# A change to a kernel

A Trainium2 kernel in Tile. Each change is traced through the code before it is run; then its result is given, and at the end why.

## The inputs

From the reference program:

~~~python
D_MODEL = 1024
BATCH = 1
SEQ = 256
DEPTH = 2
GRID_W = 64
CTX_LEN = 256
HEAD_DIM = 64
ATTN_WIDTH = D_MODEL // 2
N_HEADS = ATTN_WIDTH // HEAD_DIM
KV_HEADS = N_HEADS // 4
Q_PER_KV = N_HEADS // KV_HEADS
KV_WIDTH = KV_HEADS * HEAD_DIM
WINDOW = 128
ATTN_BLOCK = WINDOW
ATTN_SCALE = HEAD_DIM ** -0.5
ROPE_BASE = 10000.0
ROPE_PAIRS = HEAD_DIM // 4
SSM_WIDTH = D_MODEL // 4
SSM_GROUP = 16
SSM_GROUPS = SSM_WIDTH // SSM_GROUP
SSM_STATE = 64
LOG_DT_MIN = math.log(1e-3)
LOG_DT_MAX = math.log(1e-1)
CONV_WIDTH = D_MODEL // 4
CONV_K = 3
MIX_WIDTH = ATTN_WIDTH + SSM_WIDTH + CONV_WIDTH
Q_END = ATTN_WIDTH
K_END = Q_END + KV_WIDTH
V_END = K_END + KV_WIDTH
U_END = V_END + SSM_WIDTH
GB_END = U_END + CONV_WIDTH
GC_END = GB_END + CONV_WIDTH
IN_COLS = GC_END + CONV_WIDTH
SPLITS = (Q_END, K_END, V_END, U_END, GB_END, GC_END)
D_FF = ((8 * D_MODEL // 3 + 127) // 128) * 128
MACARON = 0.5
N_MOD = 9
EPS = 1e-6
NEG_INF = -1e30
~~~

The reference program's inputs, by name, type and shape:

~~~text
x: float32 [1, 256, 1024]
c: float32 [1, 1024]
ctx: float32 [1, 256, 1024]
c_ctx: float32 [1024]
w_ada: float32 [2, 1024, 9216]
b_ada: float32 [2, 9216]
norm_pre: float32 [2, 3, 1024]
norm_post: float32 [2, 3, 1024]
ffn_w_gate: float32 [2, 2, 1024, 2816]
ffn_w_up: float32 [2, 2, 1024, 2816]
ffn_w_down: float32 [2, 2, 2816, 1024]
w_in: float32 [2, 1024, 1792]
w_out: float32 [2, 1024, 1024]
attn_sink: float32 [2, 8]
ssm_lambda_re: float32 [2, 2, 16, 64]
ssm_lambda_im: float32 [2, 2, 16, 64]
ssm_log_step: float32 [2, 2, 16]
ssm_b_re: float32 [2, 2, 16, 64, 16]
ssm_b_im: float32 [2, 2, 16, 64, 16]
ssm_c_re: float32 [2, 2, 16, 16, 64]
ssm_c_im: float32 [2, 2, 16, 16, 64]
ssm_d: float32 [2, 256]
ssm_w_glu: float32 [2, 256, 256]
ssm_b_glu: float32 [2, 256]
conv_w: float32 [2, 3, 256]
~~~

## The kernel

This version passes the check below. Parts that the changes do not touch are left out, as marked.

~~~python
import math
from contextlib import ExitStack, contextmanager
import concourse.bass as bass
import concourse.tile as tile
from concourse import mybir
from concourse._compat import with_exitstack
F32 = mybir.dt.float32
F32R = mybir.dt.float32r
BF16 = mybir.dt.bfloat16
I32 = mybir.dt.int32
AF = mybir.ActivationFunctionType
OP = mybir.AluOpType
AX = mybir.AxisListType
PSUM = bass.MemoryType.PSUM
ENG = mybir.EngineType
NOSYNC = mybir.DependencyInfo(mybir.DependencyClass.NoSync, mybir.DependencyReason.DATA)
DRAM = bass.MemoryType.DRAM
D = 1024
KD = 8
NF = 22
NL = 2
SEQ = 256
CTX = 256
T = 512
EPS = 1e-6
SCALE = 64 ** -0.5
CH = 8
FGROUPS = (tuple(range(0, 5)), tuple(range(5, 10)), tuple(range(10, 15)), tuple(range(15, 22)))
RF = -27.0 / 1024
MAGIC_ROUND = 12582912.0
RAW = 4
WB = 6
FIRST = 3
SKEW_IN = 4
SLOTS = 39
ORDERED = (ENG.DVE, ENG.Activation, ENG.Pool, ENG.SP)
PO = (0, 1)
PI = (0, 1)
IP = ((), ())
KPAIRS = ((4, 5), (0, 1), (2, 6), (7, 3))
LP = (0, 1)
LT = 4
QSPLIT = (True, False)
PROG = (
    "q1 t10 u t10 U v t8 s0 t12 t8 t9 q0 q3 t11 k t12 s1 S2 w2 t9 t13 t11 t13 o0 S0 S5 T2 b0 q2 o1 V2 T5 w1 S1 b1 "
    "T0 w0 V5 S8 V0 T1 S11 e000 e050 e040 S3 T8 e210 e250 e100 e150 e140 V1 e110 e010 V8 w3 g S4 T11 e220 e120 e260 "
    "e060 e020 e340 e320 e160 e360 e270 e070 e170 w4 T3 V11 w5 T4 e370 e350 e300 e200 e130 e030 y10 e400 e240 y00 "
    "e330 S6 e310 e440 e470 e430 e410 e420 e450 V3 y30 e460 S7 e230 e550 y20 e500 T6 w7 e570 w6 e510 y40 e630 e660 "
    "e750 e540 e520 S10 e720 e740 e650 T7 e560 e760 e770 e700 S9 V6 e640 e730 e620 V4 e741 e610 e600 e771 e711 T9 "
    "e710 e670 e530 e611 y50 e751 V7 T10 e721 e361 y60 e621 e541 e701 y70 e651 e761 x0 z W1 V10 V9 e551 e601 e671 z "
    "e571 e631 e521 e731 e511 e561 e461 e661 e371 e641 e421 e201 y61 e241 W0 e341 e411 e531 e441 e301 e221 e431 "
    "e401 e451 e311 e471 e501 e331 z e131 e321 e121 e351 e251 e271 y71 e231 e261 e001 e211 y41 y51 z e161 e011 e151 "
    "e101 y31 e171 y21 e111 e141 y11 e021 e051 e071 e031 e041 e061 y01 x1",
    "t10 t8 S0 u t10 U S1 s0 r r t9 r r t8 r t12 v t12 t9 T0 S3 s1 S2 t11 T1 t11 V0 t13 t13 r r S4 r o0 S5 T2 S6 V1 "
    "o1 b0 r T4 V2 T3 V4 r b1 T5 S7 V5 r V3 T6 e001 e105 r e104 e011 e004 e100 r T7 e005 e002 e014 e101 e000 e012 g "
    "V7 r V6 e016 e006 e013 e017 e007 e015 e003 e107 e010 x0 e115 e102 e103 e114 e106 e112 e111 e117 e116 e113 e110 "
    "x1",
)
QP = ()
LPF = 4
TORD = (ENG.Activation, ENG.DVE)
UD = ((1, 0),)
UP = (1, 3, 5, 7)
KORD = (0, 4, 1, 5, 2, 6, 3, 7)
DTA = (5.1, 7.0, 6.64)
YB = (2.2, 2.9, 12.6)
YP = (45.0, 8.0, 4.12, 5.43, 8.37, 8.88, 12.75)
YS = ((6.42, 1.34, 4.28, 18.82, 6.31, 3.09, 0.29, 3.43, 7.65), (6.0, 2.0, 4.0, 16.0, 16.0, 4.0, 2.0, 4.0, 8.0))
YA = (1.0, 5.0, 0.1)
ND = 3
NDL = 2
FD = 1
class Trunk:
    def __init__(self, ctx, tc, a, out):
        self.tc, self.nc, self.a, self.out = tc, tc.nc, a, out
        self.n = 0
        self.streams = []
        self.pause = False
        P = lambda name, bufs, **k: ctx.enter_context(tc.tile_pool(name=name, bufs=bufs, **k))
        self.const = P("const", 1)
        self.slots = P("slots", SLOTS)
        self.small = P("small", 2)
        self.wpool = P("w", WB)
        self.mm = P("mm", 6, space=PSUM)
        self.ms = P("ms", 2, space=PSUM)
        self.dram = P("dram", 1, space=DRAM)
    def nm(self, s):
        self.n += 1
        return f"{s}_{self.n}"
    def slot(self, s="s", dt=F32, shape=(128, 512)):
        return self.slots.tile(list(shape), dt, name=self.nm(s), tag="s")
    def ps(self, s="p"):
        return self.mm.tile([128, 512], F32, name=self.nm(s), tag="mm")
    def pm(self, s="m"):
        return self.ms.tile([128, 512], F32, name=self.nm(s), tag="ms")
    def cst(self, name, shape, dt=F32):
        return self.const.tile(list(shape), dt, name=name)
    def tiny(self, s, w, dt=F32):
        return self.small.tile([128, w], dt, name=self.nm(s), tag=f"t_{s}_{w}_{dt}")
    def carve(self, s, w, dt=F32):
        if not self.scratch:
            t = self.slot("scr")
            self.scratch = [t[:, i * w:(i + 1) * w] for i in range(512 // w)]
        t = self.scratch.pop()
        return t if dt == F32 else t.bitcast(dt)
    def wraw(self, src, cols=1024):
        w = self.wpool.tile([128, 1024], F32, name=self.nm("wr"), tag="wr", bufs=RAW)
        self.nc.sync.dma_start(w[:, :cols], src)
        return w
    def wsplit(self, src, cols=1024, pool=False):
        nc = self.nc
        w = self.wraw(src, cols)
        h = self.wpool.tile([128, 1024], F32R, name=self.nm("wh"), tag="wh")
        nc.scalar.activation(h[:, :cols], w[:, :cols], AF.Copy)
        lo = self.wpool.tile([128, 1024], F32R, name=self.nm("wl"), tag="wl")
        eng = nc.gpsimd if pool else nc.vector
        eng.tensor_tensor(lo[:, :cols], w[:, :cols], h.bitcast(F32)[:, :cols], op=OP.subtract)
        return h, lo
    def split(self, x, lo, hi, pool=False):
        nc = self.nc
        xh = self.slot("xh", F32R)
        nc.scalar.activation(xh[:, lo:hi], x[:, lo:hi], AF.Copy)
        xl = self.slot("xl", F32R)
        (nc.gpsimd if pool else nc.vector).tensor_tensor(xl[:, lo:hi], x[:, lo:hi], xh.bitcast(F32)[:, lo:hi], op=OP.subtract)
        return xh, xl
    def mm3(self, p, w, acts, lo, hi, ks=None, start=True, stop=True, o=None):
        nc = self.nc
        o = lo if o is None else o
        po = p[:, o:o + hi - lo]
        wh, wl = w
        last = len(acts) - 1
        for i, (xh, xl) in enumerate(acts):
            k = ks[i] if ks else i
            c = slice(k * 128, k * 128 + 128)
            mm = lambda a_, x_, st, sp: nc.tensor.matmul(po, a_[:, c], x_[:, lo:hi], start=st, stop=sp,
                                                         skip_group_check=True)
            mm(wh, xh, start and i == 0, False)
            mm(wh, xl, False, False)
            mm(wl, xh, False, stop and i == last)
            self.tick(3 * (hi - lo) / 2370)
    def side(self, *gens, low=False):
        q = [list(gens), 0.0, 0.0, low]
        self.streams.append(q)
        return q
    def advance(self, q):
        while q[0]:
            try:
                q[2] = next(q[0][0])
                q[1] = 0.0
                return
            except StopIteration:
                q[0].pop(0)
        if q in self.streams:
            self.streams.remove(q)
    def tick(self, dt):
        for q in list(self.streams):
            if self.pause and q[3]:
                continue
            q[1] += dt
            if q[1] >= q[2]:
                self.advance(q)
    def drain(self, q):
        while q[0]:
            self.advance(q)
# ... lines 165 to 212 left out
    def conditioning(self):
        for s in range(2):
            self.nc.sync.dma_start(self.sb[:, s], self.a["cvec"][s:s + 1, :].to_broadcast([128, D]))
            self.nc.scalar.activation(self.sb[:, s], self.sb[:, s], AF.Silu)
    def ada_dot(self, w, l, m, b, s):
        self.nc.vector.scalar_tensor_tensor(self.junk, w, 1.0, self.sb[:, s], op0=OP.mult, op1=OP.mult,
                                            accum_out=self.mod[l][:, m, b, s:s + 1])
    def ada_end(self, l, m, bs, src=None):
# ... lines 221 to 223 left out
        mod = self.mod[l][:, m, bs]
        col = lambda x: x[:, bs, None].to_broadcast([128, n, 2])
        o = self.gs[l][s_][:, bs] if m % 3 == 1 else mod
        mod = mod if src is None else src
# ... lines 228 to 238 left out
    def ada(self, l, m, dt):
        first = 1 if l == NL - 1 and m >= 5 else 0
        if first:
            self.nc.gpsimd.memset(self.mod[l][:, m], 0.0)
        for b in range(KD):
            w = self.wraw(self.a["w_ada"][l, m, b])
            for s in range(first, 2):
                self.ada_dot(w, l, m, b, s)
            yield dt
        self.ada_end(l, m, slice(0, KD))
        yield 0.1
    def rstd_bcast(self, parts, lo, hi):
        nc = self.nc
        nb = (hi - lo) // 128
        p = parts if not isinstance(parts, tuple) else self.colsum(None, parts[0], lo, hi, True, False)
        if isinstance(parts, tuple):
            self.colsum(p, parts[1], lo, hi, False, True)
        v = self.tiny("v", 4)[:, :nb]
        nc.vector.tensor_scalar(v, p[:, :nb], 1.0 / (D * RF), EPS, op0=OP.mult, op1=OP.add)
# ... lines 258 to 294 left out
        return rb, (p[:, :256], p[:, 256:], rb[:, 256:])
    def colsum(self, p, t, lo, hi, first, last):
        p = p or self.pm("ss")
        for b in range((hi - lo) // 128):
            self.nc.tensor.matmul(p[:, b:b + 1], t[:, lo + b * 128:lo + (b + 1) * 128], self.rf[:, 0:1],
                                  start=first and b == 0, stop=last, skip_group_check=True)
        return p
    def square_acc(self, acc, src, n, lo, hi, last, sq):
        nc = self.nc
        if n == 0:
            nc.scalar.activation(acc[:, lo:hi], src[:, lo:hi], AF.Square)
        elif n == KD - 1:
            nc.scalar.activation(last[:, lo:hi], src[:, lo:hi], AF.Square)
        else:
            nc.scalar.activation(sq, src[:, lo:hi], AF.Square)
            nc.vector.tensor_tensor(acc[:, lo:hi], acc[:, lo:hi], sq, op=OP.add)
# ... lines 311 to 327 left out
    def newH(self):
        return [(self.slot("hh", F32R), self.slot("hl", F32R)) for _ in range(KD)]
# ... lines 330 to 361 left out
    def rows(self):
        nc = self.nc
        l = NL - 1
        for i in range(2):
            p = self.pm("pr")
            nc.tensor.matmul(p[:KD, :128], self.pv[l][i + 1][:, :, 1], self.ident, start=True, stop=True)
            t = self.slots.tile([128, 512], F32, name=self.nm("bt"), tag="bt", bufs=2)[:KD, :128]
            nc.scalar.activation(t, p[:KD, :128], AF.Copy)
            dr = self.dram.tile([KD, 128], F32, name=self.nm("pvr"))
# ... lines 371 to 390 left out
    def tail(self, t, y, i, U=None):
# ... lines 392 to 430 left out
    def mmr(self, p, act, w, t, o, start, stop):
        c = slice(CTX + t * 128, CTX + t * 128 + 128)
        (xh, xl), (wh, wl) = act, w
        mm = lambda x_, a_, st, sp: self.nc.tensor.matmul(p, x_[:, c], a_[:, o:o + 512], start=st, stop=sp,
                                                          skip_group_check=True)
        mm(xh, wh, start, False)
        mm(xl, wh, False, False)
        mm(xh, wl, False, stop)
    def ffn_last(self, U, pend):
        nc, a = self.nc, self.a
# ... lines 441 to 443 left out
        def glu(f, p):
            G[f] = self.slot("xh", F32R), self.slot("xl", F32R)
            gh, gl = G[f]
            g = self.slot("g")[:, lo:]
            u = p[:, 256:]
            nc.scalar.activation(g, p[:, :256], AF.Silu)
            nc.vector.tensor_tensor(u, g, u, op=OP.mult)
            nc.scalar.activation(gh[:, lo:], u, AF.Copy)
            nc.vector.tensor_tensor(gl[:, lo:], u, gh.bitcast(F32)[:, lo:], op=OP.subtract)
        def weights(f):
            return [self.wsplit(a["wgu"][l, 1, i, f], pool=i in LP or f < LPF) for i in range(2)]
        def down(f, t, h):
            if not y:
                y.extend([self.ps("yr") for _ in range(2)] for _ in range(2))
            if f not in wd:
                wd[f] = self.wsplit(a["wdr"][f], pool=2 in LP)
            self.mmr(y[t][h], G[f], wd[f], t, h * 512, f == 0, f == NF - 1)
        W = []
        for f in range(2):
            for i, tag in enumerate(("wh", "wl")):
                w = self.wpool.tile([128, 1024], F32, name=self.nm("wf"), tag=tag)
# ... lines 465 to 480 left out
        H = self.newH()
# ... lines 482 to 503 left out
    def skewed(self, units, H, pend, done):
        W = {}
        for i, (span, q) in enumerate(pend):
            self.drain(q)
            lo, hi, s = span
            use = [n for n, u in enumerate(units) if s in u[1]]
            have = list(W)[-(WB // 2):] if i else []
            use = [n for n in have[::-1] if n in use] + [n for n in use if n not in have]
            first = use[:2]
            for n in first:
                if n not in have:
                    W[n] = units[n][0]()
            ps = [self.ps("sk") for _ in first]
            for k in range(KD):
# ... lines 518 to 522 left out
            for n in use[2:]:
                if n not in have:
                    W[n] = units[n][0]()
                p = self.ps("sk")
                for h, w in enumerate(W[n]):
                    self.mm3(p, w, H, lo, hi, None, h == 0, True, h * 256)
                done(n, p, span)
    def ffn(self, l, j, H, pend, nxt, order=None):
# ... lines 531 to 534 left out
        for gi, fs in enumerate(FGROUPS):
            G = {}
            def glu(f, pg, pu, lo, hi, late=False):
                if f not in G:
                    G[f] = self.slot("xh", F32R), self.slot("xl", F32R)
                gh, gl = G[f]
                g = (self.own("tbb1") if late else self.slot("g"))[:, lo:hi]
                nc.scalar.activation(g, pg, AF.Silu)
                nc.vector.tensor_tensor(pu, g, pu, op=OP.mult)
                nc.scalar.activation(gh[:, lo:hi], pu, AF.Copy)
                nc.vector.tensor_tensor(gl[:, lo:hi], pu, gh.bitcast(F32)[:, lo:hi], op=OP.subtract)
            def weights(f, pool=True):
                return [self.wsplit(a["wgu"][l, j, i, f], pool=pool and i in PI) for i in range(2)]
            def gate_up(f, ws, lo, hi, late=False):
                ps = [self.ps("pgu") for _ in range(2)]
                for p, w in zip(ps, ws):
                    self.mm3(p, w, H, lo, hi)
                glu(f, ps[0][:, lo:hi], ps[1][:, lo:hi], lo, hi, late)
            rest = fs
            if gi == 0 and not isinstance(pend, list):
                rest = fs[FIRST:]
                new = lambda s: self.wpool.tile([128, 1024], F32R, name=self.nm(s), tag=s)
# ... lines 557 to 567 left out
            elif gi == 0:
                rest = fs[SKEW_IN:]
                units = [(lambda f=f: weights(f), (0, 1)) for f in fs[:SKEW_IN]]
                self.skewed(units, H, pend, lambda n, p, span: glu(fs[n], p[:, :256], p[:, 256:], *span[:2]))
            if gi == 0:
                self.pause = False
            for f in rest:
                ws = weights(f, gi == 0 and f != fs[FIRST] * FD)
# ... lines 576 to 582 left out
            def evac(d, lo, hi, c=0):
                if gi == 0:
                    nc.scalar.activation(y[d][:, lo:hi], pd[d][:, lo:hi], AF.Copy)
                else:
                    nc.vector.tensor_tensor(y[d][:, lo:hi], y[d][:, lo:hi], pd[d][:, lo:hi], op=OP.add)
                if lastg:
                    self.square_acc(yacc, y[d], c, lo, hi, ysq, pd[d][:, lo:hi])
            def down(d):
                return self.wsplit(a["wd"][2 * l + j, d, :, fs[0] * 128:(fs[-1] + 1) * 128], n * 128,
                                   pool=lastg and d % 2 in PO)
            def downs(ds, lo, hi):
                for ks in (range(n - 1), range(n - 1, n)):
                    for d in ds:
                        if not ks.start:
                            if d not in wd:
                                wd[d] = down(d)
                            pd[d] = self.ps("pd")
                        self.mm3(pd[d], wd[d], acts[ks.start:ks.stop], lo, hi, ks, ks.start == 0, ks.stop == n)
            if not lastg:
                downs(range(ND), 0, T)
# ... lines 603 to 607 left out
            H2 = self.newH()
            yacc, ysq = (self.own("tvv", 2) for _ in range(2))
            for q in [q for q in self.streams if q[3]]:
                self.drain(q)
# ... lines 612 to 629 left out
    def own(self, tag, bufs=1):
        return self.slots.tile([128, 512], F32, name=self.nm(tag), tag=tag, bufs=bufs)
# ... lines 632 to 654 left out
    def ssm_params(self):
# ... lines 656 to 679 left out
        pw = self.wpool.tile([128, 1024], F32, name=self.nm("pw"), tag="wr", bufs=RAW)[:, :2 * 9 * w]
# ... lines 681 to 722 left out
        self.pw = [self.dram.tile([128, 512], F32, name=self.nm("pw")) for _ in range(2)]
# ... lines 724 to 728 left out
        for _ in range(2):
            v.tensor_tensor(self.m8, self.m8, self.m8, op=OP.mult)
        u8 = self.un
        for _ in range(3):
# ... lines 733 to 742 left out
        def like(x):
            if len(x.shape) == 3:
                return x.rearrange("p (a b) -> p a b", a=orr.shape[1])
            return x
# ... lines 747 to 753 left out
    def ssm_tables(self, l):
        nc, a, g = self.nc, self.a, self.nc.gpsimd
        dr = lambda s, n=1024: self.dram.tile([128, n], F32, name=self.nm(s))
        tb = self.own
        for gh in range(2):
            self.M[l, gh] = dr("M")
# ... lines 760 to 803 left out
        zd = self.dram.tile([256, 240], F32, name=self.nm("Z"))
        for gq in range(4):
            gs = slice(4 * gq, 4 * gq + 4)
            ws = slice(4 * gq, 4 * gq + 4)
            VV = []
# ... lines 809 to 893 left out
    def ssm_chunks1(self, u):
        nc = self.nc
        ut = []
        for half in range(2):
            t = self.wpool.tile([128, 1024], F32, name=self.nm("ut"), tag="wr", bufs=RAW)
# ... lines 899 to 911 left out
    def ssm_chunks2(self, ut):
        nc = self.nc
        U = []
# ... lines 915 to 927 left out
    def ssm_states(self, l, gh, U):
        nc = self.nc
        v = nc.vector
        E, pe = [], []
        for ri in range(2):
            w = self.wraw(self.W[l, gh, ri])
            p = self.ps("pe")
            for i in range(8):
                for d in range(2):
                    hf = slice(64 * d, 64 * d + 64)
                    nc.tensor.matmul(p[hf, i * 64:(i + 1) * 64], w[:, i * 128 + 64 * d:i * 128 + 64 * d + 64],
                                     U[8 * gh + i][:, 64 * d:64 * d + 64], start=True, stop=True,
                                     skip_group_check=True, tile_position=(0, 64 * d))
            e = self.own("tx", 2)
            nc.scalar.activation(e, p, AF.Copy)
            E.append(e)
            pe.append(p)
        R = []
        for i in range(3):
            r = self.own("tvv", 2) if i < 2 else self.own("tt")
            nc.sync.dma_start(r, self.R[l, gh, i])
            R.append(r)
        co, si, rho = R
        tt = [self.own("tw"), self.own("tz")]
        X = [self.own("tc"), self.own("tpw")]
        for i in range(2):
            nc.gpsimd.tensor_tensor(tt[i], E[1 - i], si, op=OP.mult)
        for i, o in enumerate((OP.add, OP.subtract)):
            v.tensor_tensor(pe[i], pe[i], co, op=OP.mult)
            v.tensor_tensor(X[i], pe[i], tt[i], op=o)
        Y = [self.own(f"tbb{i}") for i in range(2)]
        for i in range(2):
            v.tensor_tensor_scan(Y[i], rho, X[i], 0.0, op0=OP.mult, op1=OP.add)
        S = [self.slot("S") for _ in range(2)]
        z = lambda x: x.rearrange("p (g c) -> p g c", c=64)
        f, r = slice(0, 64), slice(64, 128)
        for i, o, tags in ((1, OP.add, ("tw", "tz")), (0, OP.subtract, ("tc", "tpw"))):
            tt = [self.own(t) for t in tags]
            nc.gpsimd.tensor_tensor(tt[1], Y[1 - i], si, op=OP.mult)
            v.tensor_tensor(tt[0], Y[i], co, op=OP.mult)
            s, t0, t1 = z(S[i]), z(tt[0]), z(tt[1])
            v.memset(s[f, :, 0:1], 0.0)
            v.memset(s[r, :, 31:32], 0.0)
            v.tensor_tensor(s[f, :, 1:64], t0[f, :, 0:63], t1[f, :, 0:63], op=o)
            v.tensor_tensor(s[r, :, 30::-1], t0[r, :, 0:31], t1[r, :, 0:31], op=o)
            v.tensor_tensor(s[r, :, 63:31:-1], t0[r, :, 31:63], t1[r, :, 31:63], op=o)
        return S
    def ssm_out(self, l, gh, U, S, lo):
        nc = self.nc
        cl = lo // CH
        n = 64 - cl
        m = self.wraw(self.M[l, gh])
        vt = [self.wraw(self.V[l, gh, ri]) for ri in range(2)]
        yt = self.wpool.tile([128, 1024], F32, name=self.nm("yt"), tag="wr", bufs=RAW)
        ng, r = 128 // n, 8 * n // 128
        p = self.ps("py")
        for k in range(r):
            for i in range(3):
                for q in range(ng):
                    g = q * r + k
                    u = S[i - 1][:, g * 64 + cl:g * 64 + 64] if i else U[8 * gh + g][:, cl:64]
                    nc.tensor.matmul(p[n * q:n * q + n, k * 128:k * 128 + 128], u,
                                     (vt[i - 1] if i else m)[:, g * 128:g * 128 + 128], start=i == 0, stop=i == 2,
                                     skip_group_check=True, tile_position=(0, n * q))
        o = yt[:, :128 * r].rearrange("p (j g h) -> p g j h", j=CH, g=r)
        pv = p[:, :128 * r].rearrange("p (g j h) -> p g j h", g=r, j=CH)
        nc.scalar.activation(o[:, :r // 2], pv[:, :r // 2], AF.Copy)
        nc.vector.tensor_copy(o[:, r // 2:], pv[:, r // 2:])
        return yt
    def ssm_back(self, yt, lo):
        nc = self.nc
        cl = lo // CH
        n = 64 - cl
        p = self.ps("pyt")
        pv = p.rearrange("p (c j) -> p c j", j=CH)
        for j in range(CH):
            for q in range(128 // n):
                c = slice(n * q, n * q + n)
                nc.tensor.matmul(pv[c, cl:, j], yt[c, j * n:j * n + n], self.ident[c, c], start=True, stop=True,
                                 skip_group_check=True, tile_position=(n * q, n * q))
        g = self.slot("gelu")[:, lo:]
        x = p[:, lo:]
        nc.scalar.activation(g, x, AF.Square, scale=math.sqrt(0.044715))
        nc.vector.scalar_tensor_tensor(g, g, 1.0, x, op0=OP.add, op1=OP.mult)
        nc.scalar.activation(g, g, AF.Tanh, scale=math.sqrt(2.0 / math.pi))
        nc.vector.scalar_tensor_tensor(g, g, 1.0, x, op0=OP.add, op1=OP.mult)
        return g
    def ssm_glu(self, l, G, cat, lo):
        nc = self.nc
        wg = self.slot("wglu")
        nc.sync.dma_start(wg, self.a["w_glu"][l])
        for half in range(2):
            p = self.ps("pglu")
            for k in range(2):
                nc.tensor.matmul(p[:, lo:], wg[:, k * 256 + half * 128:k * 256 + half * 128 + 128], G[k],
                                 start=k == 0, stop=k == 1)
            o = p[:, lo:]
            nc.scalar.activation(o, o, AF.Tanh, bias=self.misc[:, l, 16 + half:17 + half], scale=0.25)
            nc.vector.scalar_tensor_tensor(o, o, 1.0, G[half], op0=OP.add, op1=OP.mult)
            ch, cl = self.slot("xh", F32R), self.slot("xl", F32R)
            nc.scalar.activation(ch[:, lo:], o, AF.Copy, scale=0.25)
            nc.vector.scalar_tensor_tensor(cl[:, lo:], o, 0.25, ch.bitcast(F32)[:, lo:], op0=OP.mult, op1=OP.subtract)
            cat[6 + half] = ch, cl
    def attn_s(self, l, i, q, k, qt):
        nc = self.nc
        S = [self.ps("S") for _ in range(2)]
        for part in ((qt,) if qt is not None else (0, 1)):
            for ab in range(2):
                pr = slice(64 * ab, 64 * ab + 64)
                if qt is not None:
                    o, qo = S[ab], CTX + qt * 128
                else:
                    o, qo = S[ab][:, part * 256:part * 256 + 256], part * 128
                xy = ((0, 0), (1, 0), (0, 1)) if len(q) > 1 else ((0, 0),)
                for n, (x, y) in enumerate(xy):
                    nc.tensor.matmul(o, q[x][pr, qo:qo + 128], k[y][pr, :o.shape[1]], start=n == 0,
                                     stop=qt is None and n == len(xy) - 1, skip_group_check=True, tile_position=(64 * ab, 0))
        if qt is not None:
            c = 384 if qt == 0 else 256
            for ab in range(2):
                nc.tensor.matmul(S[ab][:, c:c + 128], self.identb, self.trib[:, qt], start=False, stop=True,
                                 skip_group_check=True)
        n = 1 if qt is not None else 2
        w = 512 // n
        mx = self.tiny("mx", 4)
        for ab in range(2):
            nc.vector.tensor_reduce(mx[:, n * ab:n * ab + n], S[ab].rearrange("p (n k) -> p n k", n=n), axis=AX.X,
                                    op=OP.max)
        sink = self.misc[:, l, 4 * i:4 * i + 2 * n] if n == 2 else self.misc[:, l, 4 * i:4 + 4 * i:2]
        cols = [slice(j, j + 1) for j in range(2 * n)]
        nm, es, sm = (self.tiny(t, 4) for t in ("nm", "es", "sm"))
        for c in cols:
            nc.vector.tensor_scalar(nm[:, c], mx[:, c], -SCALE, sink[:, c], op0=OP.mult, op1=OP.min)
        for c in cols:
            nc.vector.tensor_scalar(es[:, c], nm[:, c], sink[:, c], None, op0=OP.subtract)
        Pm = [self.slot("P") for _ in range(2)]
        part = lambda j: Pm[j // n][:, j % n * w:j % n * w + w]
        for j in range(2 * n):
            nc.scalar.activation(part(j), S[j // n][:, j % n * w:j % n * w + w], AF.Exp, bias=nm[:, j:j + 1],
                                 scale=SCALE, accum_out=sm[:, j:j + 1])
        nc.scalar.activation(es[:, :2 * n], es[:, :2 * n], AF.Exp)
        for c in cols:
            nc.vector.tensor_scalar(sm[:, c], sm[:, c], es[:, c], None, op0=OP.add)
        rd = self.tiny("rd", 4)[:, :2 * n]
        nc.vector.reciprocal(rd, sm[:, :2 * n])
        for j in range(2 * n):
            nc.scalar.activation(part(j), part(j), AF.Copy, scale=rd[:, j:j + 1])
        return Pm
    def attn_t(self, Pm, qt):
        nc = self.nc
        PT = []
        for ab in range(2):
            pt = self.pm("pt")
            for j in range(4):
                o = j if qt is not None else 2 * (j % 2) + j // 2
                nc.tensor.transpose(pt[:, o * 128:(o + 1) * 128], Pm[ab][:, j * 128:(j + 1) * 128], self.ident)
            t = self.slot("PT")
            if ab:
                nc.vector.tensor_copy(t, pt)
            else:
                nc.scalar.activation(t, pt, AF.Copy)
            PT.append(t)
        return PT
    def attn_pv(self, PT, vt, cat, i, qt):
        nc = self.nc
        O = self.ps("O")
        nk, w = (4, 128) if qt is not None else (2, 256)
        for kt in range(nk):
            for ab in range(2):
                pr = slice(64 * ab, 64 * ab + 64)
                nc.tensor.matmul(O[pr, :w], vt[:, kt * 128 + 64 * ab:kt * 128 + 64 * ab + 64],
                                 PT[ab][:, kt * w:(kt + 1) * w], start=kt == 0, stop=kt == nk - 1,
                                 skip_group_check=True, tile_position=(0, 64 * ab))
        ch, cl = cat[i]
        o = 0 if qt is None else CTX + qt * 128
        nc.scalar.activation(ch[:, o:o + w], O[:, :w], AF.Copy)
        nc.vector.tensor_tensor(cl[:, o:o + w], O[:, :w], ch.bitcast(F32)[:, o:o + w], op=OP.subtract)
    def mixer(self, l, H, pend, newH):
        nc, a = self.nc, self.a
        last = l == NL - 1
        both = self.spans
        lo = CTX if last else 0
        ev, cat = {}, {}
        def evac(t, p, lo, hi=T):
            if t not in ev:
                ev[t] = self.slot("wi")
            nc.scalar.activation(ev[t][:, lo:hi], p, AF.Copy)
        def rope(t):
            s = ev[t]
            sw = self.slot("sw")
            mask = [(i + 16) % 32 for i in range(32)]
            nc.vector.stream_shuffle(sw[:, 256:], s[:, 256:], mask)
            nc.gpsimd.tensor_tensor(sw[:, 256:], sw[:, 256:], self.ropec[:, 1], op=OP.mult)
            nc.gpsimd.tensor_tensor(s[:, 256:], s[:, 256:], self.ropec[:, 0], op=OP.mult)
            nc.gpsimd.tensor_tensor(s[:, 256:], s[:, 256:], sw[:, 256:], op=OP.add)
        pi = {}
        def tile_in(t):
            if t not in pi:
                pi[t] = self.ps("pw"), self.wsplit(a["w_in"][l, t], pool=t in IP[last])
                self.mm3(pi[t][0], pi[t][1], H[:4], lo, T, range(4), True, False)
                return
            p, w = pi.pop(t)
            self.mm3(p, w, H[4:], lo, T, range(4, 8), False, True)
            evac(t, p[:, lo:], lo)
            if t >= 12:
                conv(t - 12)
        def conv(h):
            z = ev[12 + h]
            cw = self.misc[:, l, 18 + 3 * h:21 + 3 * h]
            nc.gpsimd.tensor_tensor(z[:, lo:], z[:, lo:], ev[10 + h][:, lo:], op=OP.mult)
            o = self.slot("cv")
            nc.gpsimd.tensor_scalar(o[:, lo:], z[:, lo:], cw[:, 1:2], None, op0=OP.mult)
            for slo, shi, _ in (both[1:] if last else both):
                nc.vector.scalar_tensor_tensor(o[:, slo + 1:shi], z[:, slo:shi - 1], cw[:, 0:1], o[:, slo + 1:shi],
                                               op0=OP.mult, op1=OP.add)
                nc.vector.scalar_tensor_tensor(o[:, slo:shi - 1], z[:, slo + 1:shi], cw[:, 2:3], o[:, slo:shi - 1],
                                               op0=OP.mult, op1=OP.add)
            nc.gpsimd.tensor_tensor(o[:, lo:], o[:, lo:], ev[8 + h][:, lo:], op=OP.mult)
            cat[4 + h] = self.split(o, lo, T)
        units = [(lambda t=t: [self.wsplit(a["w_in"][l, t + i], pool=i in PI) for i in range(2)],
                  (1,) if last and t >= 4 else (0, 1)) for t in range(0, 8, 2)]
        def done(n, p, span):
            for h in range(2):
                t = 2 * n + h
                evac(t, p[:, h * 256:h * 256 + 256], span[0], span[1])
                if span[2] == 1 and (t == 2 or t >= 4):
                    rope(t)
        self.skewed(units, H, pend, done)
        u = [ev[0], ev[1]]
        U, ut, vt = [], [], self.slot("vt")
        def vtok():
            pv = self.pm("pvt")
            for tt in range(4):
                nc.tensor.transpose(pv[:, tt * 128:(tt + 1) * 128], ev[3][:, tt * 128:(tt + 1) * 128], self.ident)
            nc.scalar.activation(vt, pv, AF.Copy)
        S, yt, G = [], [], []
        for i in range(4):
            cat[i] = (self.slot("ch", F32R), self.slot("cl", F32R))
        if not last:
            y = [self.slot("y") for _ in range(KD)]
            yacc, ysq = self.slot("yacc"), self.slot("ysq")
        wo, po, ny, H2, out = {}, {}, ([], []), [], []
        def weight(d):
            wo[d] = self.wsplit(a["w_out"][l, d], pool=True)
        def part(d, k, s):
            lo, hi, _ = both[s]
            p, done = po.setdefault((d, s), ([], []))
            if not p:
                p.append(self.ps("po"))
            self.mm3(p[0], wo[d], [cat[k]], lo, hi, [k], not done, len(done) == KD - 1)
            done.append(k)
        def oevac(d, s):
            lo, hi, _ = both[s]
            p = po.pop((d, s))[0][0][:, lo:hi]
            nc.scalar.activation(y[d][:, lo:hi], p, AF.Copy)
            self.square_acc(yacc, y[d], len(ny[s]), lo, hi, ysq, p)
            ny[s].append(d)
        def bound(s):
            if not out:
                H2.extend(newH())
            g = self.boundary(y, (yacc, ysq), l, 1, both[s], (H2, l, 2))
            out.append((both[s], self.side(g) if s else [[g], 0.0, 0.0, False]))
            self.advance(out[s][1])
        qs, ks = {}, []
        def qsplit(i):
            qs[i] = self.split(ev[4 + i], lo, T, pool=i in QP)
        def ksplit():
            ks.extend(self.split(ev[2], 0, T))
        wr, yr, us, q = {}, {}, [], []
        def rows_out(t, h, k):
            i = [k in z for z in KPAIRS].index(True)
            if (h, i) not in wr:
                wr[h, i] = self.wsplit(a["w_outr"][h, i], pool=True)
            p, done = yr.setdefault((t, h), ([], []))
            if not p:
                p.append(self.ps("yr"))
            self.mmr(p[0], cat[k], wr[h, i], t, KPAIRS[i].index(k) * 512, not done, len(done) == KD - 1)
            done.append(k)
        def halves():
            return [us[d // 2][:, d % 2 * 256:d % 2 * 256 + 256] for d in range(KD)]
        def tail(t):
            if not us:
                us.extend(self.slot("u") for _ in range(KD // 2))
            q.append(self.tail(t, [yr[t, h][0][0] for h in range(2)], 0, halves()))
            for _ in range(2 - t):
                next(q[t])
        rows = self.rows() if last else None
        units = [(i, qt) for i in range(4) for qt in ((0, 1) if last else (0, 1, None))]
        P, PT = {}, {}
        def attn_s(n):
            i, qt = units[n]
            if not QSPLIT[last]:
                qs[i] = ev[4 + i],
            P[n] = self.attn_s(l, i, qs[i], ks if QSPLIT[last] else (ev[2],), qt)
        def early_out(n):
            if last:
                rows_out(n // 100, n // 10 % 10, n % 10)
            else:
                part(n // 100, n // 10 % 10, n % 10)
        steps = dict(
            t=tile_in, u=lambda n: ut.extend(self.ssm_chunks1(u)), U=lambda n: U.extend(self.ssm_chunks2(ut)),
            v=lambda n: vtok(), k=lambda n: ksplit(), q=qsplit,
            s=lambda n: S.append(self.ssm_states(l, n, U)), o=lambda n: yt.append(self.ssm_out(l, n, U, S[n], lo)),
            b=lambda n: G.append(self.ssm_back(yt[n], lo)), w=weight, r=lambda n: next(rows, None),
            g=lambda n: self.ssm_glu(l, G, cat, lo), e=early_out, x=tail if last else bound, S=attn_s,
            y=lambda n: oevac(n // 10, n % 10), z=lambda n: self.advance(out[0][1]), W=weight,
            T=lambda n: PT.update({n: self.attn_t(P.pop(n), units[n][1])}),
            V=lambda n: self.attn_pv(PT.pop(n), vt, cat, *units[n]))
        for step in PROG[last].split():
            steps[step[0]](int(step[1:] or 0))
        return (halves(), q) if last else (H2, out)
    @contextmanager
    def in_order(self, *engines):
        ins = self.nc.cur_bb.bb.instructions
        last = ins[-1]
        yield
        prev = {}
        for i in ins[next(k for k in reversed(range(len(ins))) if ins[k] is last) + 1:]:
            if i.engine in engines:
                if i.engine in prev:
                    self.tc.add_manual_dep(i, prev[i.engine], NOSYNC, reason="in_order")
                prev[i.engine] = i.name
    def first(self, H, ws):
        nc, a = self.nc, self.a
        g0, sh = self.gs[0][0], self.mod[0]
        cs = self.slot("cvp")
        nc.gpsimd.memset(cs[:, :256], 0.0)
        cv = cs[:, :256].rearrange("p (k s) -> p k s", k=KD)
        sel = cs[:, 256:258]
        nc.scalar.activation(self.cv, self.cv, AF.Silu)
        nc.vector.tensor_copy(cv[:, :, :2], self.cv)
        rows, xn = {}, {}
        def row(d, *ms):
            if d not in rows:
                rows[d] = self.ps("ad") if d < 2 else self.pm("ad")
            for m in ms or range(2):
                w = self.wraw(a["w_ada0"][d, m])
                for k in range(KD):
                    g = slice(k % 4 * 32, k % 4 * 32 + 32)
                    nc.tensor.matmul(rows[d][g, m * 128:m * 128 + 128], cv[:, k], w[:, k * 128:k * 128 + 128],
                                     start=k < 4, stop=k >= 4, skip_group_check=True, tile_position=(0, k % 4 * 32))
        acc = self.slot("xacc")
        for d in range(KD):
            sq = self.slot("xq") if d else acc
            nc.scalar.activation(sq, self.x[d], AF.Square)
            if d:
                nc.vector.tensor_tensor(acc, acc, sq, op=OP.add)
        row(0, 0)
        p = self.colsum(None, acc, 0, T, True, True)
        nc.vector.tensor_reduce(sel, self.ident.rearrange("p (i s) -> p s i", i=4)[:, :2], axis=AX.X, op=OP.add)
        nc.vector.tensor_copy(self.identb, self.ident)
        def copy(d):
            t = self.own("tx", 2)[:, :256]
            nc.scalar.activation(t, rows[d][:, :256], AF.Copy)
            rows[d] = rows[d], t
        def weights(lo, hi):
            for (h, l_), src in ws:
                w = self.slot("wr0")[:, :hi - lo]
                nc.sync.dma_start(w, src[:, lo:hi])
                nc.scalar.activation(h[:, lo:hi], w, AF.Copy)
                nc.gpsimd.tensor_tensor(l_[:, lo:hi], w, h.bitcast(F32)[:, lo:hi], op=OP.subtract)
        def norm(d):
            xn[d] = self.own(("tw", "tz", "tc")[d % 3])
            for lo, hi in ((0, CTX), (CTX, T)) if d == 0 else ((0, T),):
                nc.vector.tensor_tensor(xn[d][:, lo:hi], self.x[d][:, lo:hi], rb[:, lo:hi], op=OP.mult)
        def sums(d):
            p, t = rows.pop(d)
            o = p[:, None, 256:260]
            for m in range(2):
                nc.tensor.matmul(o[:, 0, 2 * m:2 * m + 2], t[:, m * 128:m * 128 + 128], sel, start=True, stop=True,
                                 skip_group_check=True)
            for m in (1, 0):
                self.ada_end(0, m, slice(d, d + 1), o[:, :, 2 * m:2 * m + 2])
        def out(d):
            xh, xl = H[d]
            h = self.slot("h32")
            for lo, hi, s in self.spans:
                g, b = g0[:, d, s:s + 1], sh[:, 0, d, s:s + 1]
                nc.scalar.activation(xh[:, lo:hi], xn[d][:, lo:hi], AF.Identity, bias=b, scale=g)
                nc.vector.tensor_scalar(h[:, lo:hi], xn[d][:, lo:hi], g, b, op0=OP.mult, op1=OP.add)
            nc.vector.tensor_tensor(xl, h, xh.bitcast(F32), op=OP.subtract)
        gen = self.rstd_bcast(p, 0, T)
        next(gen)
        row(0, 1)
        weights(0, 256)
        copy(0)
        bs = self.bada[:, :, 1::3]
        nc.vector.tensor_scalar(bs, bs, 1.0, None, op0=OP.add)
        sums(0)
        try:
            next(gen)
        except StopIteration as e:
            rb = e.value[0]
        norm(0)
        out(0)
        norm(1)
        row(1)
        copy(1)
        def between(d, n):
            if n == 1 and d < KD - 1:
                sums(d + 1)
                out(d + 1)
                if d < KD - 2:
                    norm(d + 2)
            if n == 4 and d < KD - 2:
                row(d + 2)
                copy(d + 2)
# ... lines 1335 to 1338 left out
        for d in range(KD):
            yield lambda n: between(d, n)
        self.conditioning()
    def run(self):
        self.setup()
        H = self.newH()
        pend = self.first
        self.pause = True
        for l in range(NL):
            last = l == NL - 1
            if l == 0:
                bg = [self.side(*[self.ada(0, m, DTA[0]) for m in (2, 3, 4, 5, 6, 7)], low=True),
                      self.side(self.ssm_params(), self.ssm_tables(0), low=True)]
            else:
                bg = [self.side(*[self.ada(1, m, DTA[2]) for m in (3, 4, 5, 6, 7, 8)], low=True)]
            H2, pend = self.ffn(l, 0, H, pend, (l, 1), self.spans[::-1] if last else None)
            for q in bg:
                self.drain(q)
            H3, pend = self.mixer(l, H2, pend, self.newH)
            if last:
                self.ffn_last(H3, pend)
            else:
# ... lines 1361 to 1366 left out
def trunk_kernel(ctx: ExitStack, tc: tile.TileContext, a, out):
    ctx.enter_context(tc.manual_schedule(engines={mybir.EngineType.PE}))
    Trunk(ctx, tc, a, out).run()
def _pack(i):
    import numpy as np
    f = lambda x: np.ascontiguousarray(np.asarray(x))
    i = {k: np.asarray(v) for k, v in i.items()}
    o = {}
# ... lines 1375 to 1393 left out
    at = w[:, :512].reshape(NL, 2, 4, 64, D).transpose(0, 2, 1, 3, 4).reshape(NL, 512, D)
# ... lines 1395 to 1399 left out
    sk = np.broadcast_to(sk[None, :, :, :, None], (128, NL, 4, 2, 2)).reshape(128, NL, 16)
    pp = lambda x: x.reshape(NL, 2, 128).transpose(2, 0, 1)
    cw = i["conv_w"].reshape(NL, 3, 2, 128).transpose(3, 0, 2, 1).reshape(128, NL, 6)
    o["misc"] = f(np.concatenate([sk, pp(i["ssm_b_glu"]), cw], axis=2))
    lay = lambda x: x.transpose(1, 3, 0, 2).reshape(128, NL * 16)
    ls = np.broadcast_to(i["ssm_log_step"][..., None], (NL, 2, 16, 64))
    o["ssm_par"] = f(np.stack([lay(i["ssm_lambda_re"]), lay(i["ssm_lambda_im"]), lay(ls)], axis=1))
# ... lines 1407 to 1414 left out
    o["k_mask16"] = f(np.tile(np.eye(32, 16, dtype=np.float32), (4, 1)))
# ... lines 1416 to 1431 left out
def build(arrays):
    import concourse.bacc as _bacc
    nc = _bacc.Bacc("TRN2", target_bir_lowering=False, num_devices=1)
    a = {k: nc.dram_tensor(f"in_{k}_dram", v.shape, mybir.dt.from_np(v.dtype), kind="ExternalInput").ap()
         for k, v in arrays.items()}
    out = nc.dram_tensor("out_0_dram", (2, 128, D), F32, kind="ExternalOutput").ap()
    with tile.TileContext(nc, schedule_with_timeline_sim=True) as tc:
        trunk_kernel(tc, a, out)
    return nc
def kernel(**inputs):
    import numpy as _np
    from concourse.bass_utils import run_bass_kernel_spmd as _run
    arrays = _pack(inputs)
    nc = build(arrays)
    r = _run(nc, [{f"in_{k}_dram": v for k, v in arrays.items()}], core_ids=[0])
    got = r.results[0]["out_0_dram"]
    return _np.ascontiguousarray(_np.asarray(got).reshape(1, SEQ, D))
~~~

## The check

Each version is built for the chip and then run in the instruction-level simulator with its race detector on. The run must end, and the outputs must be finite and agree with the reference within bounds. A version can fail by a data race, a semaphore race, a deadlock, NaN or inf, wrong values, a read of memory that it has not written, or a refusal by the build. The simulator fills memory that was never written with NaN and refuses most reads of bytes that still belong to an earlier tile. Tile gives a tile its slot at its first write; tiles of one tag take their slots in the order in which the code first writes them, while other ready work may be reordered; a deadlock over slots is found when the kernel is built. The race detector takes semaphore waits and drains, with what follows from them, as order. Queue order serves between TensorE's matmuls and transposes, except in the row-tile case below; on another engine it does not order a compute instruction's write after an earlier compute instruction's read, whatever the distance. It also counts as data races, when nothing orders them, two engines on one PSUM bank and 32-partition quadrant, reads included; two matmuls from different row tiles of one tiling mode into one bank and quadrant; and two Pool instructions in which different Q7 cores both read or both write the same 16 partitions, the cores being counted from each operand's start partition. A wait on an engine's compute instruction covers its earlier compute instructions. Most reads of SBUF or PSUM bytes last written under another tensor's name are refused, padding included.

## Change 1, to the kernel above

~~~diff
--- before.py
+++ after.py
@@ -42,8 +42,8 @@
 LT = 4
 QSPLIT = (True, False)
 PROG = (
-    "q1 t10 u t10 U v t8 s0 t12 t8 t9 q0 q3 t11 k t12 s1 S2 w2 t9 t13 t11 t13 o0 S0 S5 T2 b0 q2 o1 V2 T5 w1 S1 b1 "
-    "T0 w0 V5 S8 V0 T1 S11 e000 e050 e040 S3 T8 e210 e250 e100 e150 e140 V1 e110 e010 V8 w3 g S4 T11 e220 e120 e260 "
+    "q0 t10 k u t10 U q1 S2 v t8 s0 t12 T2 S5 t8 t9 V2 q3 t12 T5 s1 S0 t9 w2 t11 V5 q2 T0 t13 S8 t11 V0 o0 t13 S1 "
+    "b0 o1 w1 b1 w0 T1 S11 e000 e050 e040 S3 T8 e210 e250 e100 e150 e140 V1 e110 e010 V8 w3 g S4 T11 e220 e120 e260 "
     "e060 e020 e340 e320 e160 e360 e270 e070 e170 w4 T3 V11 w5 T4 e370 e350 e300 e200 e130 e030 y10 e400 e240 y00 "
     "e330 S6 e310 e440 e470 e430 e410 e420 e450 V3 y30 e460 S7 e230 e550 y20 e500 T6 w7 e570 w6 e510 y40 e630 e660 "
     "e750 e540 e520 S10 e720 e740 e650 T7 e560 e760 e770 e700 S9 V6 e640 e730 e620 V4 e741 e610 e600 e771 e711 T9 "
~~~

### Trace

1. One hunk, `PROG[0]`, layer 0's mixer. From "q1 t10 u ..." to "... T1 S11" the steps are permuted. `k`, `S2`, `T2`, `S5`, `V2`, `T5`, `V5` move ahead of the closing `t11`/`t13`. Touched, among others: slot tag "s" (39 buffers), PSUM tags "mm" (6) and "ms" (2), and the w pool. No shape, index or semaphore is edited.

2. Is a step lost or doubled? Both versions hold q0–q3, two each of t8–t13, u, U, v, k, s0, s1, S0 S1 S2 S5 S8 S11, T0 T1 T2 T5, V0 V2 V5, w0–w2, o0 o1, b0 b1. The multisets agree.

3. Does any step read a name too early? S2 is unit (0, None): it needs `qs[0]` and `ks`, given by q0 and k. S5 needs q1, S8 needs q2; both precede. V2 reads `vt`, written by v. conv(0) at the second t12 needs ev[10] and ev[8], both closed. conv(1) at the second t13 needs ev[11] and ev[9], both closed. o0 follows s0 and o1 follows s1. No Python error or unwritten read.

4. Do PSUM banks run out? `tile_in` holds one mm tile between its two visits. Open tiles are t10, then t8, t12, then t9, then t11, t13: at most two, plus two for S or pe and one for O. That is five of six, so "mm" alone closes.

5. Tag "s" entering PROG: H has 8 pairs = 16, ev[0..7] = 8, giving 24. By its uses, U has 16 operands of 128 fp32 columns, 2048 columns, which is four [128,512] slots if packed there. The body of `ssm_chunks2` is left out, so four is an inference. H[:4] is read until t13's first visit and H[4:] until its second, so H stays.

6. Counting the new order after each step: q0 25 (two in, ev[4] out); k 26; u 24 (ev[0], ev[1] out); t10 closed 25; U 29; q1 30; S2 32; v 32; s0 34; T2 34 (PT in, P out); S5 36; t8 closed 37; V2 37 (PT out, cat[0] in); q3 38; t12's evac 39.

7. Does conv(0) block at 39? `nc.gpsimd.tensor_tensor(z[:, lo:], z[:, lo:], ev[10 + h]...)` is ev[10]'s last read, so "cv" takes its slot. ev[12] and ev[8] free before the split, which fills 39; freeing cv leaves 38. This closes. T5 exchanges P for PT: 38.

8. The 38 by name: H 16, ev[6] 1, qs0/qs1/qs3 6, ks 2, U 4, vt 1, S of s0 2, cat[0] 2, cat[4] 2, PT5 2. Next comes s1: `S = [self.slot("S") for _ in range(2)]`. The first takes slot 39; the second needs a release.

9. Can PE run ahead to release one? Its order is manual: s1, S0, closing t9, opening t11, V5. None of those matmuls needs an "s" slot as output, and the PSUM they hold is S0 2, t9 1, t11 1, O 1 = 5 of 6. V5's matmuls can therefore read PT5 and free two. That leaves 37, so s1's second S makes 38 and S0's first P 39.

10. S0's second P is the fortieth. The next slot users on PE are T0's transposes. Could T0 free P[0] alone? `nc.vector.reciprocal(rd, sm[:, :2 * n])` reads both heads' sums, and the second comes from the Exp that writes P[1]. P[0] is scaled only afterwards, so T0 cannot start.

11. Other releases: ev[6] leaves with q2, but its split tiles are first written after P[1], ev[9] and cat[1] in tag order. H[:4] leaves at the opening t13, behind T0 on PE. S and U leave at o0/o1, later still. qs and ks serve later scores; cat serves the output projection. So P[1] waits for a slot, T0 for P[1], and t13 for T0: a cycle.

12. The old order by the same count: 36 after s1, 38 after S2, 39 at t9's close, then t13's opening matmuls free eight. T2 came after that, so no transpose stood between a full pool and H's release. The 39 agrees with `SLOTS = 39`.

13. Races: the permuted steps still use Tile-managed tiles, and row-tiled S matmuls write separate S[ab] banks. No unordered access is visible.

14. Forecast: slot exhaustion in tag "s" at S0/T0, over by one tile, found as a deadlock when built. Doubt rests on U's four slots; at three, T0 would run and t13 would relieve the pool.

Verdict before the run: it deadlocks (chance of passing: 25 in 100).

### Result

The version deadlocked.

~~~text
DeadlockException: Deadlock detected!
Tile P_930_5320 (needed by I-5322, InstActivation from kernel.py::1066) is waiting for a slot of tag 's' of pool 'slots' (bufs=39); all of that tag's slots are held by P_929_5319, S_863_5035, S_864_5036, S_917_5279, S_918_5280, U_825_4876, U_827_4883, U_829_4890, U_831_4897, ch_791_4786, cl_792_4787, hh_624_3517, hh_626_3519, hh_628_3521, hh_630_3523, hh_632_3525, hh_634_3527, hh_636_3529, hh_638_3531, hl_625_3518, hl_627_3520, hl_629_3522, hl_631_3524, hl_633_3526, hl_635_3528, hl_637_3530, hl_639_3532, vt_790_4785, wi_773_4540, xh_809_4804, xh_815_4827, xh_832_4899, xh_892_5173, xh_896_5199, [cut]
If the tiles on a line above must be live at the same time, raise bufs= for their tag or give some of them another tag.
  line 1445, in kernel: nc = build(arrays)
  line 1438, in build: with tile.TileContext(nc, schedule_with_timeline_sim=True) as tc:
~~~

## Trying a fix

Steps 10 and 11 found it: P_929 is S0's first `P`, P_930 its second, and hh/hl_624 to 639 are the sixteen tiles of H. `S0` and `T0` precede the opening `t13` in `PROG[0]`; a repair must let `t13` free `H[:4]` before `S0` writes.

~~~diff
--- before.py
+++ after.py
@@ -43,5 +43,5 @@
 QSPLIT = (True, False)
 PROG = (
-    "q0 t10 k u t10 U q1 S2 v t8 s0 t12 T2 S5 t8 t9 V2 q3 t12 T5 s1 S0 t9 w2 t11 V5 q2 T0 t13 S8 t11 V0 o0 t13 S1 "
+    "q0 t10 k u t10 U q1 S2 v t8 s0 t12 T2 S5 t8 t9 V2 q3 t12 T5 s1 t9 w2 t11 V5 q2 t13 S0 t11 T0 S8 V0 o0 t13 S1 "
     "b0 o1 w1 b1 w0 T1 S11 e000 e050 e040 S3 T8 e210 e250 e100 e150 e140 V1 e110 e010 V8 w3 g S4 T11 e220 e120 e260 "
     "e060 e020 e340 e320 e160 e360 e270 e070 e170 w4 T3 V11 w5 T4 e370 e350 e300 e200 e130 e030 y10 e400 e240 y00 "
~~~

After `s1` tag "s" holds 38, and `ev[9]` makes 39. `cat[1]` waits, but `t13` opens on PE with at most six "mm" banks and frees eight tiles. With `cat[1]` and q2's pair the count is 34, S0 36, closing t11 37, PT0 at most 39, S8 39 once T0 has freed its P tiles. Then V0, o0 and closing t13 release more. The new risk is that full pool at S8; no bank count exceeds six, so a pass is likely. Chance of passing: 83 in 100.

The patched version passed the check.

The pass confirms that the build no longer deadlocks and that every check holds; the patched version was not run on a chip. It does not confirm the slot counts one by one. The patch gives up `S0` ahead of closing `t9`: `S0` now follows the opening `t13`, and `T0` and `S8` follow the closing `t11`. The sentence before the patch that a repair must let `t13` free `H[:4]` before `S0` writes is too strict. The cycle needs `T0` ahead of the opening `t13`; `S0`'s second `P` could wait for its slot if the opening `t13` could still run. Moving `T0` alone behind the opening `t13` was not tested.

## Why change 1 failed

Two rules decide it. By the check's description, tiles of tag "s" take slots in code order of first write. By `tc.manual_schedule(engines={mybir.EngineType.PE})`, PE keeps the order of the code. So a release that stands on PE behind a step which waits for that very release never comes. In the original order all attention transposes stood after both visits of `t13`, so none of them stood between the full pool at the closing `t9` and the last reads of `H[:4]`.

On a chip. The build stops while the instructions are being ordered, so no program exists and nothing reaches a chip.

The trace in hindsight. Steps 8 to 11 decided it, and they hold: with T0 standing between the blocked P[1] and t13 on PE, the pool could not be relieved. The pass of the patched version, which only reorders steps, bears this out.

Step 1 is false where it says "`k`, `S2`, ... move ahead of the closing `t11`/`t13`". In the old order k and S2 already stood before the closing t11 and t13; of the seven steps named, only T2, S5, V2, T5 and V5 crossed them. The list also leaves out q2, S0, T0 and S8, which moved ahead of the closing t11 as well, and V0 and o0, which moved ahead of the closing t13. The verdict does not rest on this.

Step 5's four U slots rested on left-out `ssm_chunks2`; the message names four U tiles and settles that doubt. Step 14's three-slot case was not run.

To carry over. When steps are reordered in a manually ordered PE stream, count the shared slot tag in first-write order, and check that the instructions whose reads must free a slot do not stand behind a PE instruction that waits, directly or through another engine, for a tile which needs that slot.
